# A change to a kernel

A Trainium2 kernel in Tile. Each change is traced through the code before it is run; then its result is given, and at the end why.

## The inputs

From the reference program:

~~~python
D_MODEL = 1024
BATCH = 1
SEQ = 512
DEPTH = 1
PLE_DIM = 256
ATTN_WIDTH = D_MODEL // 2
CONV_WIDTH = D_MODEL - ATTN_WIDTH
ATTN_HEAD_DIM = 64
N_ATTN_HEADS = ATTN_WIDTH // (2 * ATTN_HEAD_DIM)
ATTN_V_DIM = 2 * ATTN_HEAD_DIM
QK_COLS = N_ATTN_HEADS * 2 * ATTN_HEAD_DIM
V_COLS = N_ATTN_HEADS * ATTN_V_DIM
IN_COLS = 2 * QK_COLS + V_COLS + 2 * CONV_WIDTH
CONV_KERNEL = 31
ROPE_THETA = 10000.0
Q_BLOCK = 128
N_PEER_HEADS = 8
N_KEYS = 128
N_EXPERTS = N_KEYS * N_KEYS
PEER_TOPK = 16
PEER_QUERY_DIM = 256
PEER_HALF = PEER_QUERY_DIM // 2
PEER_CHUNK = 128
EPS = 1e-6
kernel_name = "hymba_conv_diffattn_peer_ple"
_drawn_inputs = setup_inputs
def setup_inputs(seed: int = 0) -> dict:
    key = jax.random.key(seed)
    ks = jax.random.split(key, 24)
    f32 = jnp.float32
    nrm = lambda k, shape, s: jax.random.normal(k, shape, f32) * s
    gain = lambda k, shape: 1.0 + 0.02 * jax.random.normal(k, shape, f32)
    L, D = DEPTH, D_MODEL
    return {
        "x": nrm(ks[0], (BATCH, SEQ, D), 1.0),
        "p": nrm(ks[1], (DEPTH, BATCH, SEQ, PLE_DIM), 1.0),
        "attn_norm_g": gain(ks[2], (L, D)),
        "w_in": nrm(ks[3], (L, D, IN_COLS), D ** -0.5),
        "lambda_q1": nrm(ks[4], (L, ATTN_HEAD_DIM), 0.1),
        "lambda_k1": nrm(ks[5], (L, ATTN_HEAD_DIM), 0.1),
        "lambda_q2": nrm(ks[6], (L, ATTN_HEAD_DIM), 0.1),
        "lambda_k2": nrm(ks[7], (L, ATTN_HEAD_DIM), 0.1),
        "subln_g": gain(ks[8], (L, ATTN_V_DIM)),
        "conv_w": nrm(ks[9], (L, CONV_KERNEL, CONV_WIDTH), CONV_KERNEL ** -0.5),
        "conv_b": nrm(ks[10], (L, CONV_WIDTH), 0.02),
        "conv_ln_g": gain(ks[11], (L, CONV_WIDTH)),
        "conv_ln_b": nrm(ks[12], (L, CONV_WIDTH), 0.02),
        "w_out": nrm(ks[13], (L, D, D), D ** -0.5),
        "ffn_norm_g": gain(ks[14], (L, D)),
        "peer_wq": nrm(ks[15], (L, D, N_PEER_HEADS * PEER_QUERY_DIM), D ** -0.5),
        "peer_keys": nrm(ks[16], (L, 2, N_KEYS, PEER_HALF), PEER_HALF ** -0.5),
        "peer_u": nrm(ks[17], (L, N_EXPERTS, D), D ** -0.5),
        "peer_v": nrm(ks[18], (L, N_EXPERTS, D), N_PEER_HEADS ** -0.5),
        "ple_norm_g": gain(ks[19], (L, D)),
        "ple_w_gate": nrm(ks[20], (L, D, D), D ** -0.5),
        "ple_w_proj": nrm(ks[21], (L, PLE_DIM, D), PLE_DIM ** -0.5),
        "final_norm_g": gain(ks[22], (D,)),
    }
def setup_inputs(seed=0):
    import zlib
    import numpy as np
    out = dict(_drawn_inputs(seed))
    spreads = {}
    factors = {'subln_g': 8.811,
     'conv_ln_g': 10.033,
     'conv_ln_b': 19.228,
     'ffn_norm_g': 7.935,
     'ple_norm_g': 200.0,
     'final_norm_g': 22.378}
    for name, (base, spread) in spreads.items():
        noise = np.random.default_rng([zlib.crc32(name.encode()), seed]).standard_normal(out[name].shape)
        drawn = base * np.exp(spread * noise) if base else spread * noise
        out[name] = __import__('jax').numpy.asarray(drawn.astype(out[name].dtype))
    for name, factor in factors.items():
        out[name] = (out[name] * factor).astype(out[name].dtype)
    return out
~~~

## The kernel

This version passes the check below.

~~~python
from contextlib import ExitStack
import numpy as np
import concourse.bass as bass
import concourse.tile as tile
from concourse import mybir
from concourse._compat import with_exitstack
F32 = mybir.dt.float32
F32R = mybir.dt.float32r
BF16 = mybir.dt.bfloat16
F16 = mybir.dt.float16
U32 = mybir.dt.uint32
I32 = mybir.dt.int32
AF = mybir.ActivationFunctionType
OP = mybir.AluOpType
AX = mybir.AxisListType
PSUM = bass.MemoryType.PSUM
S, D = 512, 1024
NT = S // 128
KT = D // 128
H, HD = 4, 64
TAPS = 31
NH, NK, TOPK = 8, 128, 16
HC = 2 * NH
NA = 3
TA = NA * 128
AHEAD = 24
SPILL = 16
GT = 32
NG = TA // GT
GB = 8
AQ = "sync"
GQ = "sync"
NTAP, BAT, WARM, XB = 0, 1, 12, 3
EMB0, EMBN, TAP0, TAPD = 7, 8, 4, 2
HOUT, EMB, MIX = 1, 6, 2
RATE, LATE = 1.3, 8
EVERY = 3
FIRST, STEP, PU = 12, 2, 34
ACT_EVERY = 4
GS = 16384.0
EPS = 1e-6
LAMBDA_INIT = 0.2
NEG = -3.0e38
class Stop(Exception):
    pass
def f32(ap):
    return ap.bitcast(F32)
@with_exitstack
def hymba_layer(ctx: ExitStack, tc: tile.TileContext, I, out, dbg=None, stop=None):
    nc = tc.nc
    dbg = dbg or {}
    V, A, P, T = nc.vector, nc.scalar, nc.gpsimd, nc.tensor
    def load(dst, src):
        nc.sync.dma_start(dst, src)
    def tap(name, ap):
        if name in dbg:
            nc.sync.dma_start(dbg[name], ap)
    def split(src, hi, lo):
        A.activation(hi, src, AF.Copy)
        V.tensor_tensor(lo, src, f32(hi), op=OP.subtract)
    def mm3(ps, wh, wl, xh, xl, first, last):
        T.matmul(ps, wh, xh, start=first, stop=False)
        T.matmul(ps, wh, xl, start=False, stop=False)
        T.matmul(ps, wl, xh, start=False, stop=last)
    def rsqrt(pool, v, scale, E=V):
        shape = list(v.shape)
        a, y, w = (pool.tile(shape, F32, name="rsq%d" % i, bufs=2) for i in range(3))
        V.tensor_scalar(a, v, scale, EPS, op0=OP.mult, op1=OP.add)
        V.tensor_scalar(w.bitcast(I32), a.bitcast(I32), 1, None, op0=OP.logical_shift_right)
        V.tensor_scalar(y.bitcast(I32), w.bitcast(I32), -1.0, float(0x5F3759DF), op0=OP.mult, op1=OP.add)
        for _ in range(3):
            if shape[1] == 1:
                E.scalar_tensor_tensor(w, y, a, y, op0=OP.mult, op1=OP.mult)
            else:
                E.tensor_tensor(w, y, y, op=OP.mult)
                E.tensor_tensor(w, w, a, op=OP.mult)
            E.tensor_scalar(w, w, -0.5, 1.5, op0=OP.mult, op1=OP.add)
            E.tensor_tensor(y, y, w, op=OP.mult)
        return y
    const = ctx.enter_context(tc.tile_pool(name="const", bufs=1))
    def cload(name, shape, src, pool=None):
        t = (pool or att).tile(shape, F32, name=name)
        load(t, src)
        return t
    psf = tc.alloc_tile_pool(name="psf", bufs=6, space=PSUM)
    def bank():
        return psf.tile([128, 512], F32, name="bank")
    def bank2():
        return psf.tile([128, 512], F32, name="bank2", bufs=2)
    mid = tc.alloc_tile_pool(name="mid", bufs=1)
    cH = mid.tile([128, KT, S], F32R, name="cH")
    cL = mid.tile([128, KT, S], F32R, name="cL")
    cy = mid.tile([128, 4, S], F32, name="cy")
    att = tc.alloc_tile_pool(name="att", bufs=1, side="right")
    inp = tc.alloc_tile_pool(name="inp", bufs=1)
    ones = const.tile([128, 128], F32, name="ones")
    V.memset(ones, 1.0)
    eps = const.tile([128, 1], F32, name="eps")
    V.memset(eps, EPS)
    A.activation(att.tile([128, 1], F32, name="first"), eps, AF.Identity)
    warm = bank2()
    for _ in range(WARM):
        T.matmul(warm[:, 0:128], ones, ones, start=True, stop=True)
    g1 = cload("g1", [128, KT], I["g1"])
    xTs = []
    raw0, hi0, lo0 = (inp.tile([128, KT, 128], d, name=n, bufs=b) for d, n, b in ((F32, "wraw", 3), (F32R, "whi", 2), (F32R, "wlo", 2)))
    for k in range(KT):
        if k in (0, 2):
            load(raw0[:, 2 * k:2 * k + 4], I["w_in"][16, :, 2 * k:2 * k + 4])
        xT = inp.tile([128, S], F32, name="xT", bufs=XB)
        load(xT, I["xT"][:, k])
        xTs.append(xT)
    aH = inp.tile([128, KT, S], F32R, name="aH")
    aL = inp.tile([128, KT, S], F32R, name="aL")
    for k in range(KT):
        if k in (0, 2):
            ks = slice(2 * k, 2 * k + 4)
            split(raw0[:, ks], hi0[:, ks], lo0[:, ks])
        A.activation(aH[:, k], xTs[k], AF.Identity, scale=g1[:, k:k + 1])
        V.scalar_tensor_tensor(aL[:, k], xTs[k], g1[:, k:k + 1], f32(aH[:, k]), op0=OP.mult, op1=OP.subtract)
    def weight(src, shape):
        raw = inp.tile(shape, F32, name="wraw", bufs=3)
        load(raw, src)
        hi = inp.tile(shape, F32R, name="whi", bufs=2)
        lo = inp.tile(shape, F32R, name="wlo", bufs=2)
        split(raw, hi, lo)
        return hi, lo
    def proj(i, w=None):
        hi, lo = w or weight(I["w_in"][i], [128, KT, 128])
        ps = bank()
        for k in range(KT):
            mm3(ps, hi[:, k], lo[:, k], aH[:, k], aL[:, k], k == 0, k == KT - 1)
        return ps
    PADW = TAPS - 1
    u = mid.tile([128, 4, PADW + S], F32, name="u")
    V.memset(u[:, :, 0:PADW], 0.0)
    qz = att.tile([128, H, 2, S], F32, name="qz")
    for h in range(H):
        P.memset(qz[64:128, h, 0], 0.0)
        P.memset(qz[0:64, h, 1], 0.0)
    kr = att.tile([128, H, S], F32, name="kr")
    vn = att.tile([128, NT, S], F32, name="vn")
    pgs = proj(12 + 4, (hi0, lo0))
    ident = cload("ident", [128, 128], I["ident"], const)
    iota = cload("iota", [128, 128], I["iota"].to_broadcast([128, 128]), const)
    convw = cload("convw", [128, 4, TAPS], I["convw"], mid)
    convb = cload("convb", [128, 4], I["convb"], mid)
    r1 = att.tile([128, S], F32, name="r1")
    ss = att.tile([128, NT, 2], F32, name="ss")
    for t in range(NT):
        for n in range(2):
            xt = inp.tile([128, S], F32, name="xT", bufs=XB)
            load(xt, I["x"][t * 128:t * 128 + 128, n * S:n * S + S])
            A.activation(xt, xt, AF.Square, accum_out=ss[:, t, n:n + 1])
    rn = att.tile([128, NT], F32, name="rn")
    V.tensor_tensor(rn, ss[:, :, 0], ss[:, :, 1], op=OP.add)
    rn = rsqrt(att, rn, 1.0 / D)
    rp = bank2()
    for t in range(NT):
        rb = inp.tile([128, 128], F32, name="rb", bufs=2)
        V.tensor_scalar(rb, ones, rn[:, t:t + 1], None, op0=OP.mult)
        T.matmul(rp[:, t * 128:t * 128 + 128], rb, ident, start=True, stop=True)
    A.activation(r1, rp, AF.Copy)
    for ct in range(4):
        pg = pgs if ct == 0 else proj(12 + 4 + ct)
        sg = inp.tile([128, S], F32, name="sg", bufs=2)
        V.tensor_tensor(sg, pg, r1, op=OP.mult)
        A.activation(sg, sg, AF.Sigmoid)
        pv = proj(12 + ct)
        cvr = inp.tile([128, S], F32, name="cvr", bufs=2)
        V.tensor_tensor(cvr, pv, r1, op=OP.mult)
        V.tensor_tensor(u[:, ct, PADW:], cvr, sg, op=OP.mult)
    perm = cload("perm", [128, 128], I["perm"])
    cos = cload("cos", [128, S], I["cos"])
    sin = cload("sin", [128, S], I["sin"])
    cmask = cload("cmask", [128, 128], I["cmask"])
    clng = cload("clng", [128, 4], I["clng"], mid)
    clnb = cload("clnb", [128, 4], I["clnb"], mid)
    subg = cload("subg", [128, 1], I["subg"])
    lams = cload("lams", [128, 4, HD], I["lams"].to_broadcast([128, 4, HD]))
    maskb = att.tile([128, 128], BF16, name="maskb")
    identb = att.tile([128, 128], BF16, name="identb")
    A.activation(maskb, cmask, AF.Copy)
    A.activation(identb, ident, AF.Copy)
    V.tensor_tensor(cos, cos, r1, op=OP.mult)
    V.tensor_tensor(sin, sin, r1, op=OP.mult)
    lp = att.tile([128, 2, HD], F32, name="lp")
    lam = att.tile([128, 4], F32, name="lam")
    V.tensor_tensor(lp, lams[:, 0::2], lams[:, 1::2], op=OP.mult)
    V.tensor_reduce(lam[:, 0:2], lp, axis=AX.X, op=OP.add)
    A.activation(lam[:, 0:2], lam[:, 0:2], AF.Exp)
    V.tensor_tensor(lam[:, 2:3], lam[:, 1:2], lam[:, 0:1], op=OP.subtract)
    V.tensor_scalar(lam[:, 3:4], lam[:, 2:3], -LAMBDA_INIT, None, op0=OP.add)
    nlam = lam[:, 3:4]
    V.tensor_scalar(subg, subg, 1.0 - LAMBDA_INIT, None, op0=OP.mult)
    vps = [bank() for _ in range(NT)]
    for k2 in range(KT // 2):
        hi, lo = weight(I["w_v"][k2], [128, 2, S])
        for j in range(2):
            k = 2 * k2 + j
            for t in range(NT):
                sl = slice(t * 128, t * 128 + 128)
                mm3(vps[t], aH[:, k, sl], aL[:, k, sl], hi[:, j], lo[:, j], k == 0, k == KT - 1)
    for t in range(NT):
        A.activation(vn[:, t], vps[t], AF.Identity, scale=rn[:, t:t + 1])
    def qk(h):
        for isk in range(2):
            ps = proj(4 * isk + h)
            raw = inp.tile([128, S], F32, name="qraw", bufs=2)
            A.activation(raw, ps, AF.Copy, scale=1.0 if isk else HD ** -0.5)
            pp = bank2()
            T.matmul(pp, perm, raw, start=True, stop=True)
            rot = inp.tile([128, S], F32, name="rot", bufs=2)
            V.tensor_tensor(rot, pp, sin, op=OP.mult)
            V.tensor_tensor(raw, raw, cos, op=OP.mult)
            if isk:
                V.tensor_tensor(kr[:, h], raw, rot, op=OP.add)
            else:
                for c in range(2):
                    sl = slice(c * HD, c * HD + HD)
                    V.tensor_tensor(qz[sl, h, c], raw[sl], rot[sl], op=OP.add)
    zz = att.tile([128, H, NT, 5], F32, name="zz")
    obank, un = {}, {}
    def att_scores(h, t):
        W = (t + 1) * 128
        pr = []
        for c in range(2):
            ps = bank()
            T.matmul(ps[:, :W], qz[:, h, c, t * 128:W], kr[:, h, :W], start=True, stop=False)
            T.matmul(ps[:, t * 128:W], identb, maskb, start=False, stop=True)
            nm = att.tile([128, 1], F32, name="nm", bufs=8)
            V.tensor_reduce(nm, ps[:, :W], axis=AX.X, op=OP.max, negate=True)
            p = att.tile([128, S], F32, name="p%d" % c, bufs=MIX + 2)
            A.activation(p[:, :W], ps[:, :W], AF.Exp, bias=nm, accum_out=zz[:, h, t, c:c + 1])
            pr.append(p)
        un[h, t] = pr
    def att_mix(h, t):
        W = (t + 1) * 128
        z = zz[:, h, t]
        pr = un[h, t]
        V.reciprocal(z[:, 2:4], z[:, 0:2])
        V.tensor_scalar(z[:, 4:5], z[:, 3:4], z[:, 0:1], nlam, op0=OP.mult, op1=OP.mult)
        V.scalar_tensor_tensor(pr[0][:, :W], pr[1][:, :W], z[:, 4:5], pr[0][:, :W], op0=OP.mult, op1=OP.add)
        tp = bank()
        for kb in range(t + 1):
            T.transpose(tp[:, kb * 128:kb * 128 + 128], pr[0][:, kb * 128:kb * 128 + 128], ident)
        aT = att.tile([128, S], F32, name="aT", bufs=2)
        A.activation(aT[:, :W], tp[:, :W], AF.Copy)
        un[h, t] = aT
    def att_value(h, t):
        if t == 0:
            obank[h] = bank2()
        aT = un.pop((h, t))
        for kb in range(t + 1):
            T.matmul(obank[h][:, t * 128:t * 128 + 128], aT[:, kb * 128:kb * 128 + 128],
                     vn[:, kb, h * 128:h * 128 + 128], start=kb == 0, stop=kb == t)
        if t == NT - 1:
            sub_norm(h)
    ob = {}
    def sub_norm(h):
        osb = att.tile([128, NT, 128], F32, name="osb", bufs=2)
        of = att.tile([128, NT], F32, name="of", bufs=2)
        for t in range(NT):
            A.activation(osb[:, t], obank[h][:, t * 128:t * 128 + 128], AF.Square, scale=zz[:, h, t, 2:3], accum_out=of[:, t:t + 1])
        if h < H - 1:
            of = rsqrt(att, of, 1.0 / 128, P)
        else:
            A.activation(of, of, AF.Sqrt, bias=eps, scale=1.0 / 128)
            V.reciprocal(of, of)
        V.tensor_tensor(of, of, zz[:, h, :, 2], op=OP.mult)
        V.tensor_tensor(osb, obank[h].rearrange("p (t v) -> p t v", t=NT), of[:, :, None].to_broadcast([128, NT, 128]), op=OP.mult)
        ob[h] = osb
    def head_out(h):
        tp = bank()
        for t in range(NT):
            T.transpose(tp[:, t * 128:t * 128 + 128], ob[h][:, t], ident)
        A.activation(cH[:, h], tp, AF.Identity, scale=subg)
        V.scalar_tensor_tensor(cL[:, h], tp, subg, f32(cH[:, h]), op0=OP.mult, op1=OP.subtract)
    emb = []
    def embed_load():
        pv, wv = (I[i].rearrange("(k p) n -> p k n", p=128) for i in ("pT", "wp"))
        for src in (pv, wv[:, :, 0:512], wv[:, :, 512:]):
            emb.append(inp.tile([128, KT, 128], F32, name="wraw", bufs=3).rearrange("p (k a) c -> p k (a c)", k=2))
            load(emb[-1], src)
    ed = tc.dram_tile([NT, 128, D], F32, name="e_spill")
    def embed(t, n):
        ps = bank()
        for k in range(2):
            T.matmul(ps, emb[0][:, k, t * 128:t * 128 + 128], emb[1 + n][:, k], start=k == 0, stop=k == 1)
        es = inp.tile([128, S], F32, name="cvr", bufs=2)
        A.activation(es, ps, AF.Copy)
        load(ed[t, :, n * 512:n * 512 + 512], es)
    cps = {}
    def taps(ct):
        if NTAP:
            cps[ct] = bank()
            for j in range(TAPS - NTAP, TAPS):
                dg = inp.tile([128, 128], F32, name="dg", bufs=4)
                A.activation(dg, ident, AF.Copy, scale=convw[:, ct, j:j + 1])
                T.matmul(cps[ct], dg, u[:, ct, j:j + S], start=j == TAPS - NTAP, stop=j == TAPS - 1)
    units = [(h, t) for h in range(H) for t in range(NT)]
    emb_at = list(range(EMB0, EMB0 + EMBN))
    tap_at = list(range(TAP0, TAP0 + 4 * TAPD, TAPD))
    qk(0)
    qk(1)
    for i in range(len(units) + MIX + 1):
        if i < len(units):
            h, t = units[i]
            att_scores(h, t)
            if t == 1 and h + 2 < H:
                qk(h + 2)
        if 0 <= i - MIX < len(units):
            att_mix(*units[i - MIX])
        if 0 <= i - MIX - 1:
            h, t = units[i - MIX - 1]
            att_value(h, t)
            if t == HOUT and h > 0:
                head_out(h - 1)
        if i == EMB:
            embed_load()
        if i in tap_at:
            taps(tap_at.index(i))
        if i in emb_at:
            embed(*divmod(emb_at.index(i), 2))
    for i in range(len(emb_at), 8):
        embed(*divmod(i, 2))
    head_out(H - 1)
    tap("kr", kr)
    tap("vn", vn)
    inp.release()
    att.release()
    wop = tc.alloc_tile_pool(name="wop", bufs=1, reuse_waits="tile")
    woH, woL = [], []
    for k in range(KT):
        raw = wop.tile([128, D], F32, name="woraw", bufs=2)
        load(raw, I["w_out"][k * 128:(k + 1) * 128])
        woH.append(wop.tile([128, D], F32R, name="woH%d" % k))
        woL.append(wop.tile([128, D], F32R, name="woL%d" % k))
        split(raw, woH[k], woL[k])
    for ct in range(4):
        V.tensor_scalar(cy[:, ct], u[:, ct, 0:S], convw[:, ct, 0:1], convb[:, ct:ct + 1], op0=OP.mult, op1=OP.add)
        for j in range(1, TAPS - NTAP):
            V.scalar_tensor_tensor(cy[:, ct], u[:, ct, j:j + S], convw[:, ct, j:j + 1], cy[:, ct], op0=OP.mult, op1=OP.add)
        if NTAP:
            V.tensor_tensor(cy[:, ct], cy[:, ct], cps[ct], op=OP.add)
    tap("cy", cy)
    mean = bank2()
    for ct in range(4):
        T.matmul(mean, ones, cy[:, ct], start=ct == 0, stop=ct == 3)
    mu = wop.tile([128, S], F32, name="mu")
    A.activation(mu, mean, AF.Copy, scale=1.0 / 512)
    var = bank2()
    for ct in range(4):
        V.tensor_tensor(cy[:, ct], cy[:, ct], mu, op=OP.subtract)
        sq = wop.tile([128, S], F32, name="csq", bufs=2)
        A.activation(sq, cy[:, ct], AF.Square)
        T.matmul(var, ones, sq, start=ct == 0, stop=ct == 3)
    A.activation(mu, var, AF.Sqrt, bias=eps, scale=1.0 / 512)
    V.reciprocal(mu, mu)
    for ct in range(4):
        V.tensor_tensor(cy[:, ct], cy[:, ct], mu, op=OP.mult)
        A.activation(cy[:, ct], cy[:, ct], AF.Silu, scale=clng[:, ct:ct + 1], bias=clnb[:, ct:ct + 1])
        split(cy[:, ct], cH[:, H + ct], cL[:, H + ct])
    hd = tc.dram_tile([NT, 128, D], F32, name="h1_spill")
    ad = tc.dram_tile([SPILL, 128, TA], F32, name="a_spill")
    gd = tc.dram_tile([NG, 128, NK, GT], F32, name="g_spill")
    mB = const.tile([128, D], F32, name="mB")
    bidx = const.tile([128, NH * TOPK], U32, name="bidx")
    bgate = const.tile([128, NH * TOPK], F32, name="bgate")
    mhl = tc.alloc_tile_pool(name="mhl", bufs=1, side="right", reuse_waits="tile")
    mTH = mhl.tile([128, KT, S], F32R, name="mTH")
    mTL = mhl.tile([128, KT, S], F32R, name="mTL")
    op = tc.alloc_tile_pool(name="op", bufs=2, reuse_waits="tile")
    fg = op.tile([128, D], F32, name="fg", bufs=1)
    load(fg, I["fg"].to_broadcast([128, D]))
    pss = {}
    def outp(t, n, k0, k1):
        if k0 == 0:
            pss[t, n] = bank()
        sl = slice(t * 128, t * 128 + 128)
        ns = slice(n * 512, n * 512 + 512)
        for k in range(k0, k1):
            mm3(pss[t, n], cH[:, k, sl], cL[:, k, sl], woH[k][:, ns], woL[k][:, ns], k == 0, k == KT - 1)
    ms = {}
    def norm2(t):
        sl = slice(t * 128, t * 128 + 128)
        xt = op.tile([128, D], F32, name="xt")
        load(xt, I["x"][sl])
        h1 = op.tile([128, D], F32, name="h1")
        for n in range(2):
            ns = slice(n * 512, n * 512 + 512)
            V.tensor_tensor(h1[:, ns], pss[t, n], xt[:, ns], op=OP.add)
        load(hd[t], h1)
        rs = op.tile([128, 2], F32, name="rs")
        for n in range(2):
            ns = slice(n * 512, n * 512 + 512)
            A.activation(xt[:, ns], h1[:, ns], AF.Square, accum_out=rs[:, n:n + 1])
        V.tensor_tensor(rs[:, 0:1], rs[:, 0:1], rs[:, 1:2], op=OP.add)
        inv = rsqrt(op, rs[:, 0:1], 1.0 / D)
        ms[t] = mB if t == NA else op.tile([128, D], F32, name="m")
        for n in range(2):
            ns = slice(n * 512, n * 512 + 512)
            V.scalar_tensor_tensor(ms[t][:, ns], h1[:, ns], inv, fg[:, ns], op0=OP.mult, op1=OP.mult)
    def turn(t):
        sl = slice(t * 128, t * 128 + 128)
        for g in range(2):
            tp = bank2()
            for j in range(4):
                k = 4 * g + j
                T.transpose(tp[:, j * 128:j * 128 + 128], ms[t][:, k * 128:k * 128 + 128], ident)
            tv = tp.rearrange("p (k t) -> p k t", k=4)
            ks = slice(4 * g, 4 * g + 4)
            A.activation(mTH[:, ks, sl], tv, AF.Copy)
            V.tensor_tensor(mTL[:, ks, sl], tv, f32(mTH[:, ks, sl]), op=OP.subtract)
    for k0, k1 in ((0, H - 1), (H - 1, H)):
        for t in range(NA):
            for n in range(2):
                outp(t, n, k0, k1)
    for t in range(NA):
        for n in range(2):
            outp(t, n, H, KT)
        norm2(t)
    tap("cH", f32(cH))
    for n in range(2):
        outp(NA, n, 0, KT)
    for t in range(NA):
        turn(t)
    norm2(NA)
    turn(NA)
    tap("mTH", f32(mTH))
    tap("mTL", f32(mTL))
    tap("mB", mB)
    op.release()
    wop.release()
    mid.release()
    psf.release()
    if stop == "front":
        return mhl.release()
    psu = ctx.enter_context(tc.tile_pool(name="psu", bufs=2, space=PSUM, reuse_waits="tile"))
    psr = tc.alloc_tile_pool(name="psr", bufs=6, space=PSUM, reuse_waits="tile")
    def rbank():
        return psr.tile([128, 512], F32, name="rbank")
    gap = tc.alloc_tile_pool(name="gap", bufs=AHEAD, reuse_waits="tile")
    rbp = tc.alloc_tile_pool(name="rbp", bufs=1, side="right", reuse_waits="tile")
    urp = tc.alloc_tile_pool(name="urp", bufs=2, side="right", reuse_waits="tile")
    rt = tc.alloc_tile_pool(name="rt", bufs=1, reuse_waits="tile")
    wqp = tc.alloc_tile_pool(name="wqp", bufs=2, reuse_waits="tile")
    keysT = wqp.tile([128, 2, NK], F32, name="keysT", bufs=1)
    load(keysT, I["keysT"])
    def store(pool, n):
        return (pool.tile([128, n, NH, 2, TOPK], F32, name="sv"), pool.tile([128, n, NH, 2, TOPK], U32, name="si"),
                pool.tile([128, n, NH, TOPK], F32, name="cs"), pool.tile([128, n, NH, TOPK], U32, name="ci"))
    setA, setB = store(rt, NA), store(rbp, 1)
    sB = rbp.tile([128, NH, 2, NK], F32, name="sB")
    jrep = rbp.tile([128, TOPK, 128], F16, name="jrep")
    A.activation(jrep, iota[:, 0:TOPK, None].to_broadcast([128, TOPK, 128]), AF.Copy)
    ne1 = rt.tile([128, NA, 128], F32, name="ne1")
    e1T = rt.tile([128, NA, 128], F16, name="e1T")
    e2T = rt.tile([128, NA, 128], F16, name="e2T")
    gTH = rt.tile([128, NA, 128], F16, name="gTH")
    gTL = rt.tile([128, NA, 128], F16, name="gTL")
    irep = rt.tile([128, 128, 2], F16, name="irep")
    A.activation(irep, iota[:, :, None].to_broadcast([128, 128, 2]), AF.Copy)
    def top16(src, vals, idx, n):
        scr = rbp.tile([128, 128], F32, name="tscr", bufs=2)
        V.max(vals[:, 0:8], src)
        V.max_index(idx[:, 0:8], vals[:, 0:8], src)
        V.match_replace(scr[:, :n], vals[:, 0:8], src, NEG)
        V.max(vals[:, 8:16], scr[:, :n])
        V.max_index(idx[:, 8:16], vals[:, 8:16], scr[:, :n])
    NC0, NCAND = 4 * TOPK, 4 * TOPK + 12 * 4
    def pairs(st, t, h):
        sv, si, cs, ci = st
        cand = rbp.tile([128, NCAND], F32, name="cand", bufs=2)
        V.tensor_tensor(cand[:, 0:NC0].rearrange("p (a b) -> p a b", a=4), sv[:, t, h, 0, 0:4][:, :, None].to_broadcast([128, 4, TOPK]),
                        sv[:, t, h, 1][:, None, :].to_broadcast([128, 4, TOPK]), op=OP.add)
        V.tensor_tensor(cand[:, NC0:].rearrange("p (a b) -> p a b", a=12), sv[:, t, h, 0, 4:TOPK][:, :, None].to_broadcast([128, 12, 4]),
                        sv[:, t, h, 1, 0:4][:, None, :].to_broadcast([128, 12, 4]), op=OP.add)
        top16(cand, cs[:, t, h], ci[:, t, h], NCAND)
    def decode(st, t):
        sv, si, cs, ci = st
        ef = rbp.tile([128, 3, NH * TOPK], F32, name="ef")
        s16 = rbp.tile([128, 2, TOPK, NH], F16, name="s16")
        V.tensor_copy(s16, si[:, t].rearrange("p h c j -> p c j h"))
        late, fa, fb = (rbp.tile([128, TOPK, NH], F32, name="dc%d" % i) for i in range(3))
        iu = rbp.tile([128, NH, TOPK], U32, name="iu")
        iv = iu.rearrange("p h k -> p k h")
        V.tensor_scalar(late, ci[:, t].rearrange("p h k -> p k h"), float(NC0), None, op0=OP.is_ge)
        for c in range(2):
            if c == 0:
                V.tensor_scalar(iu, ci[:, t], 4, None, op0=OP.logical_shift_right)
                V.tensor_copy(fa, iv)
                V.tensor_scalar(iu, ci[:, t], 2, None, op0=OP.logical_shift_right)
                V.scalar_tensor_tensor(fb, iv, -12.0, fa, op0=OP.add, op1=OP.subtract)
            else:
                V.tensor_scalar(iu, ci[:, t], 15, None, op0=OP.bitwise_and)
                V.tensor_copy(fa, iv)
                V.tensor_scalar(iu, ci[:, t], 3, None, op0=OP.bitwise_and)
                V.tensor_tensor(fb, iv, fa, op=OP.subtract)
            V.tensor_tensor(fb, fb, late, op=OP.mult)
            fi = rbp.tile([128, TOPK, NH], F16, name="fi")
            V.tensor_tensor(fi, fa, fb, op=OP.add)
            eq = rbp.tile([128, TOPK, TOPK, NH], F16, name="eq")
            ev = eq.rearrange("p j k h -> p j (k h)")
            V.tensor_tensor(ev, jrep, fi.rearrange("p k h -> p (k h)")[:, None, :].to_broadcast([128, TOPK, 128]), op=OP.is_equal)
            V.tensor_tensor(eq, eq, s16[:, c][:, :, None, :].to_broadcast([128, TOPK, TOPK, NH]), op=OP.mult)
            for n in (8, 4, 2):
                V.tensor_tensor(ev[:, 0:n], ev[:, 0:n], ev[:, n:2 * n], op=OP.add)
            V.tensor_tensor(ef[:, c], ev[:, 0], ev[:, 1], op=OP.add)
        gt = rbp.tile([128, NH, TOPK], F32, name="gts")
        V.tensor_tensor(gt, cs[:, t], cs[:, t, :, 0:1].to_broadcast([128, NH, TOPK]), op=OP.subtract)
        A.activation(gt, gt, AF.Exp)
        gs = rbp.tile([128, NH], F32, name="gs")
        V.tensor_reduce(gs, gt, axis=AX.X, op=OP.add)
        V.reciprocal(gs, gs)
        V.tensor_tensor(ef[:, 2].rearrange("p (k h) -> p h k", h=NH), gt, gs[:, :, None].to_broadcast([128, NH, TOPK]), op=OP.mult)
        return ef
    def decodeA(t):
        ef = decode(setA, t)
        tp = rbank()
        for c in range(3):
            T.transpose(tp[:, c * 128:c * 128 + 128], ef[:, c], ident)
        A.activation(ne1[:, t], tp[:, 0:128], AF.Copy, scale=-1.0)
        A.activation(e1T[:, t], tp[:, 0:128], AF.Copy)
        A.activation(e2T[:, t], tp[:, 128:256], AF.Copy)
        A.activation(gTH[:, t], tp[:, 256:384], AF.Copy, scale=GS)
        V.scalar_tensor_tensor(gTL[:, t], tp[:, 256:384], GS, gTH[:, t], op0=OP.mult, op1=OP.subtract)
    def routeB():
        for h in range(NH):
            for c in range(2):
                top16(sB[:, h, c], setB[0][:, 0, h, c], setB[1][:, 0, h, c], 128)
            pairs(setB, 0, h)
        ef = decode(setB, 0)
        V.tensor_copy(bgate, ef[:, 2])
        V.scalar_tensor_tensor(ef[:, 0], ef[:, 0], float(NK), ef[:, 1], op0=OP.mult, op1=OP.add)
        return ef[:, 0]
    ga = {}
    spilled = {AHEAD + EVERY * i + EVERY - 1: i for i in range(SPILL)}
    first = list(range(AHEAD)) + list(spilled)
    def up(c):
        raw = urp.tile([128, KT, 128], F32, name="uraw", bufs=3)
        load(raw, I["ut"][c])
        hi = urp.tile([128, KT, 128], F32R, name="uhi")
        lo = urp.tile([128, KT, 128], F32R, name="ulo")
        A.activation(hi, raw, AF.Copy)
        (P if c in first[:PU] else V).tensor_tensor(lo, raw, f32(hi), op=OP.subtract)
        ps = psu.tile([128, 512], F32, name="ups")
        for k in range(KT):
            mm3(ps[:, :TA], hi[:, k], lo[:, k], mTH[:, k, :TA], mTL[:, k, :TA], k == 0, k == KT - 1)
        if c in spilled:
            av = urp.tile([128, TA], F32, name="av")
            A.activation(av, ps[:, :TA], AF.Gelu)
            getattr(nc, AQ).dma_start(ad[spilled[c]], av)
        else:
            ga[c] = gap.tile([128, TA], F32, name="ga")
            A.activation(ga[c], ps[:, :TA], AF.Gelu)
    for h in range(NH):
        for c in range(2):
            raw = wqp.tile([128, KT, 128], F32, name="qraw", bufs=3)
            load(raw, I["wq"][2 * h + c])
            hi = wqp.tile([128, KT, 128], F32R, name="qhi")
            lo = wqp.tile([128, KT, 128], F32R, name="qlo")
            A.activation(hi, raw, AF.Copy)
            P.tensor_tensor(lo, raw, f32(hi), op=OP.subtract)
            ps = rbank()
            for k in range(KT):
                mm3(ps, hi[:, k], lo[:, k], mTH[:, k], mTL[:, k], k == 0, k == KT - 1)
            qT = wqp.tile([128, S], F32, name="qT")
            A.activation(qT, ps, AF.Copy)
            sp = rbank()
            for t in range(NT):
                T.matmul(sp[:, t * 128:t * 128 + 128], qT[:, t * 128:t * 128 + 128], keysT[:, c], start=True, stop=True)
            A.activation(sB[:, h, c], sp[:, NA * 128:], AF.Copy)
            for t in range(NA):
                top16(sp[:, t * 128:t * 128 + 128], setA[0][:, t, h, c], setA[1][:, t, h, c], 128)
        for t in range(NA):
            pairs(setA, t, h)
    wqp.release()
    gst = tc.alloc_tile_pool(name="gst", bufs=2, reuse_waits="tile")
    for c in first[:FIRST]:
        up(c)
    nu = FIRST
    for t in range(NA):
        decodeA(t)
        for b in range(128 // GT):
            stage = gst.tile([128, NK, GT], F32, name="stage")
            for g in range(GT // GB):
                tk = b * GT + g * GB
                if g % STEP == 0 and nu < len(first):
                    up(first[nu])
                    nu += 1
                sh = [128, GB // 2, 128, 2]
                def pairwise(v):
                    return v[:, t, tk:tk + GB].rearrange("p (g i) -> p g i", i=2)[:, :, None, :].to_broadcast(sh)
                it = irep[:, None].to_broadcast(sh)
                if g % ACT_EVERY == ACT_EVERY - 1:
                    ab = gst.tile([128, GB, 128], F16, name="ab", bufs=1)
                    for j in range(GB):
                        A.activation(ab[:, j], iota, AF.Abs, bias=ne1[:, t, tk + j:tk + j + 1])
                    o1 = gst.tile([128, GB, 128], F16, name="o1a", bufs=1)
                    A.activation(o1, ab, AF.Relu, bias=ones[:, 0:1], scale=-1.0)
                    pick1 = [o1[:, j] for j in range(GB)]
                else:
                    o1 = gst.tile(sh, F16, name="o1v")
                    V.tensor_tensor(o1, it, pairwise(e1T), op=OP.is_equal)
                    pick1 = [o1[:, j // 2, :, j % 2] for j in range(GB)]
                eq = gst.tile(sh, F16, name="eq2", bufs=1)
                o2 = gst.tile([128, 2] + sh[1:], F16, name="o2")
                V.tensor_tensor(eq, it, pairwise(e2T), op=OP.is_equal)
                V.tensor_tensor(o2[:, 0], eq, pairwise(gTH), op=OP.mult)
                V.tensor_tensor(o2[:, 1], eq, pairwise(gTL), op=OP.mult)
                for q in range(GB // 4):
                    gb = rbank()
                    for j in range(4):
                        jj = 4 * q + j
                        for i in range(2):
                            T.matmul(gb[:, j * 128:j * 128 + 128], o2[:, i, jj // 2, :, jj % 2], pick1[jj], start=i == 0, stop=i == 1)
                    t0 = g * GB + 4 * q
                    A.activation(stage[:, :, t0:t0 + 4].rearrange("p e t -> p t e"),
                                 gb.rearrange("p (t e) -> p t e", t=4), AF.Copy, scale=1.0 / GS)
            getattr(nc, GQ).dma_start(gd[t * (128 // GT) + b], stage)
    gst.release()
    rt.release()
    psr.release()
    psy = tc.alloc_tile_pool(name="psy", bufs=1, space=PSUM, reuse_waits="tile")
    def ahead(c):
        if c in spilled:
            ga[c] = gap.tile([128, TA], F32, name="ga")
            load(ga[c], ad[spilled[c]])
        else:
            up(c)
    for c in first[nu:]:
        up(c)
    eB = routeB()
    tap("bgate", bgate)
    gp = tc.alloc_tile_pool(name="gp", bufs=1, reuse_waits="tile")
    ex = tc.alloc_tile_pool(name="ex", bufs=2, reuse_waits="tile")
    xr = tc.alloc_tile_pool(name="xr", bufs=2, reuse_waits="tile")
    y = [[psy.tile([128, 512], F32, name="y%d%d" % (t, n)) for n in range(2)] for t in range(NA)]
    ba = gp.tile([128, NH * TOPK], F32, name="ba")
    bh = gp.tile([128, NH * TOPK], F32, name="bh")
    acc = gp.tile([128, D], F32, name="acc")
    gt = {}
    def down_prep(c):
        if c % 4 == 0:
            gt[c // 4] = xr.tile([128, NG, 4, GT], F32, name="gt")
            load(gt[c // 4], gd[:, :, c:c + 4, :].rearrange("g p c t -> p g c t"))
        raw = xr.tile([128, D], F32, name="vraw", bufs=3)
        load(raw, I["v"][c * 128:c * 128 + 128])
        hi = ex.tile([128, D], F32R, name="vhi")
        lo = ex.tile([128, D], F32R, name="vlo")
        split(raw, hi, lo)
        hf = xr.tile([128, TA], F32, name="hf")
        hH = ex.tile([128, TA], F32R, name="hH")
        hL = ex.tile([128, TA], F32R, name="hL")
        V.tensor_tensor(hf.rearrange("p (g t) -> p g t", g=NG), ga.pop(c).rearrange("p (g t) -> p g t", g=NG), gt[c // 4][:, :, c % 4], op=OP.mult)
        split(hf, hH, hL)
        return hi, lo, hH, hL
    def down(c, t, hi, lo, hH, hL):
        sl = slice(t * 128, t * 128 + 128)
        for w, x, l in ((hH, hi, False), (hH, lo, False), (hL, hi, True)):
            for n in range(2):
                T.matmul(y[t][n], w[:, sl], x[:, n * 512:n * 512 + 512], start=c == 0 and w is hH and x is hi,
                         stop=c == NK - 1 and l)
    def new_row():
        return gp.tile([128, D], F32, name="row", bufs=4)
    def sparse(i):
        j = i % 128
        row = new_row()
        P.indirect_dma_start(out=row, out_offset=None, in_=I["u"] if i < 128 else I["v"],
                             in_offset=bass.IndirectOffsetOnAxis(ap=bidx[:, j:j + 1], axis=0))
        if i < 128:
            scr = gp.tile([128, D], F32, name="scr")
            tc.keep_in_program_order(V.scalar_tensor_tensor(scr, row, 1.0, mB, op0=OP.mult, op1=OP.mult, accum_out=ba[:, j:j + 1]))
            if j % 32 == 31:
                js = slice(j - 31, j + 1)
                A.activation(bh[:, js], ba[:, js], AF.Gelu)
                V.tensor_tensor(bh[:, js], bh[:, js], bgate[:, js], op=OP.mult)
        elif j == 0:
            V.tensor_scalar(acc, row, bh[:, 0:1], None, op0=OP.mult)
        else:
            tc.keep_in_program_order(V.scalar_tensor_tensor(acc, row, bh[:, j:j + 1], acc, op0=OP.mult, op1=OP.add))
    def ple(t, h2, pool, pbank):
        n_ = pool.tile([128, D], F32, name="n", bufs=1)
        rs = gp.tile([128, 3], F32, name="rs2", bufs=2)
        A.activation(n_, h2, AF.Square, accum_out=rs[:, 0:1])
        V.scalar_tensor_tensor(n_, h2, rsqrt(gp, rs[:, 0:1], 1.0 / D), pg, op0=OP.mult, op1=OP.mult)
        yield
        nH, nL = (pool.tile([128, KT, 128], F32R, name=i) for i in ("nH", "nL"))
        for g in range(2):
            tp = pbank()
            for j in range(4):
                k = 4 * g + j
                T.transpose(tp[:, j * 128:j * 128 + 128], n_[:, k * 128:k * 128 + 128], ident)
            split(tp.rearrange("p (k t) -> p k t", k=4), nH[:, 4 * g:4 * g + 4], nL[:, 4 * g:4 * g + 4])
        et = pool.tile([128, D], F32, name="et", bufs=1)
        load(et, ed[t])
        yield
        for n in range(2):
            ns = slice(n * 512, n * 512 + 512)
            gps = pbank()
            for k in range(KT):
                mm3(gps, nH[:, k], nL[:, k], wgH[:, k, ns], wgL[:, k, ns], k == 0, k == KT - 1)
            sg = pool.tile([128, 512], F32, name="sg", bufs=1)
            A.activation(sg, gps, AF.Sigmoid)
            V.tensor_tensor(sg, sg, et[:, ns], op=OP.mult)
            V.tensor_tensor(h2[:, ns], h2[:, ns], sg, op=OP.add)
            A.activation(et[:, ns], h2[:, ns], AF.Square, accum_out=rs[:, 1 + n:2 + n])
            yield
        V.tensor_tensor(rs[:, 1:2], rs[:, 1:2], rs[:, 2:3], op=OP.add)
        inv = rsqrt(gp, rs[:, 1:2], 1.0 / D)
        for n in range(2):
            ns = slice(n * 512, n * 512 + 512)
            V.scalar_tensor_tensor(h2[:, ns], h2[:, ns], inv, fin[:, ns], op0=OP.mult, op1=OP.mult)
            load(out[t * 128:t * 128 + 128, ns], h2[:, ns])
        yield
    nxt = 0
    NU = NK - AHEAD
    def sched(c):
        return RATE * (c + 1 + sum(n not in spilled for n in range(AHEAD, AHEAD + min(c + 1, NU)))) - LATE
    def ups():
        return psu.tile([128, 512], F32, name="ups")
    h2 = [None] * NT
    for c in range(NK):
        if c < NU:
            ahead(AHEAD + c)
        parts = down_prep(c)
        if c == BAT:
            tc.keep_in_program_order(V.tensor_copy(bidx, eB))
        if c < NK - 2:
            for t in range(NA):
                down(c, t, *parts)
        elif c == NK - 2:
            last = parts
        while nxt < 256 and nxt < sched(c):
            sparse(nxt)
            nxt += 1
        if c == NU - 1:
            urp.release()
            rbp.release()
            mhl.release()
            tw = tc.alloc_tile_pool(name="tw", bufs=1, side="right", reuse_waits="tile")
            wgH = tw.tile([128, KT, D], F32R, name="wgH")
            wgL = tw.tile([128, KT, D], F32R, name="wgL")
            pg = tw.tile([128, D], F32, name="pg")
            load(pg, I["pg"].to_broadcast([128, D]))
            fin = tw.tile([128, D], F32, name="fin")
            load(fin, I["fin"].to_broadcast([128, D]))
        if NU <= c < NU + 2 * KT and (c - NU) % 2 == 0:
            k = (c - NU) // 2
            raw = tw.tile([128, D], F32, name="et")
            load(raw, I["wg"][k * 128:(k + 1) * 128])
            split(raw, wgH[:, k], wgL[:, k])
        if c == NU + 12:
            assert nxt == 256
            h1 = new_row()
            load(h1, hd[NA])
            V.tensor_tensor(acc, acc, h1, op=OP.add)
            tap("h2_3", acc)
            gB = ple(NA, acc, tw, ups)
            next(gB)
            for t in range(NA):
                h2[t] = new_row()
                load(h2[t], hd[t])
        if c == NU + 14:
            next(gB)
    xr.release()
    tl = tc.alloc_tile_pool(name="tl", bufs=2, reuse_waits="tile")
    gens = []
    for t in range(NA):
        down(NK - 2, t, *last)
        down(NK - 1, t, *parts)
        for n in range(2):
            ns = slice(n * 512, n * 512 + 512)
            V.tensor_tensor(h2[t][:, ns], h2[t][:, ns], y[t][n], op=OP.add)
        tap("h2_%d" % t, h2[t])
        gens.append(ple(t, h2[t], tl, ups))
    next(gens[0])
    for g in gB:
        pass
    for i in range(11):
        for t in range(NA):
            if i >= 2 * t:
                next(gens[t], None)
    tl.release()
    ex.release()
    gp.release()
    psy.release()
    gap.release()
    tw.release()
def _arrays(a):
    c = np.ascontiguousarray
    w = a["w_in"][0].reshape(KT, 128, 2560)
    t = {
        "x": c(a["x"][0]),
        "xT": c(a["x"][0].T.reshape(KT, 128, S).transpose(1, 0, 2)),
        "w_in": c(w.reshape(KT, 128, 20, 128).transpose(2, 1, 0, 3)),
        "w_v": c(w[:, :, 1024:1536].reshape(KT // 2, 2, 128, S).transpose(0, 2, 1, 3)),
        "g1": c(a["attn_norm_g"][0].reshape(KT, 128).T),
        "lams": c(np.stack([a["lambda_q1"][0], a["lambda_k1"][0], a["lambda_q2"][0], a["lambda_k2"][0]])[None]),
        "subg": c(a["subln_g"][0][:, None]),
        "convw": c(a["conv_w"][0].T.reshape(4, 128, TAPS).transpose(1, 0, 2)),
        "convb": c(a["conv_b"][0].reshape(4, 128).T),
        "clng": c(a["conv_ln_g"][0].reshape(4, 128).T),
        "clnb": c(a["conv_ln_b"][0].reshape(4, 128).T),
        "w_out": c(a["w_out"][0]),
        "fg": c(a["ffn_norm_g"]),
        "wq": c(a["peer_wq"][0].reshape(KT, 128, HC, 128).transpose(2, 1, 0, 3)),
        "keysT": c(a["peer_keys"][0].transpose(2, 0, 1)),
        "u": c(a["peer_u"][0]),
        "ut": c(a["peer_u"][0].reshape(NK, 128, KT, 128).transpose(0, 3, 2, 1)),
        "v": c(a["peer_v"][0]),
        "pg": c(a["ple_norm_g"]),
        "wg": c(a["ple_w_gate"][0]),
        "wp": c(a["ple_w_proj"][0]),
        "pT": c(a["p"][0, 0].T),
        "fin": c(a["final_norm_g"][None]),
    }
    f = np.float32
    inv = (f(1.0) / f(10000.0) ** (np.arange(32, dtype=f) * f(2.0) / f(HD))).astype(f)
    ang = np.arange(S, dtype=f)[:, None] * inv[None]
    cs, sn = np.cos(ang).T.astype(f), np.sin(ang).T.astype(f)
    t["cos"] = c(np.concatenate([cs] * 4))
    t["sin"] = c(np.concatenate([-sn, sn] * 2))
    i = np.arange(128)
    t["perm"] = (i[:, None] == (i[None] ^ 32)).astype(f)
    t["ident"] = np.eye(128, dtype=f)
    t["iota"] = i[None].astype(f)
    t["cmask"] = np.where(i[None] <= i[:, None], f(0), f(NEG)).astype(f)
    return t
def kernel(**inputs):
    import concourse.bacc as bacc
    from concourse.bass_utils import run_bass_kernel_spmd
    nc = bacc.Bacc("TRN2", target_bir_lowering=False, num_devices=1)
    arrays = _arrays({k: np.asarray(v) for k, v in inputs.items()})
    I = {k: nc.dram_tensor("in_%s" % k, v.shape, F32, kind="ExternalInput").ap() for k, v in arrays.items()}
    out = nc.dram_tensor("out_0_dram", (S, D), F32, kind="ExternalOutput").ap()
    with tile.TileContext(nc) as tc:
        hymba_layer(tc, I, out)
    r = run_bass_kernel_spmd(nc, [{"in_%s" % k: v for k, v in arrays.items()}], core_ids=[0])
    return r.results[0]["out_0_dram"].reshape(1, S, D)
~~~

## The check

Each version is built for the chip and then run in the instruction-level simulator with its race detector on. The run must end, and the outputs must be finite and agree with the reference within bounds. A version can fail by a data race, a semaphore race, a deadlock, NaN or inf, wrong values, a read of memory that it has not written, or a refusal by the build. The simulator fills memory that was never written with NaN and refuses most reads of bytes that still belong to an earlier tile. Tile gives a tile its slot at its first write; tiles of one tag take their slots in the order in which the code first writes them, while other ready work may be reordered; a deadlock over slots is found when the kernel is built.

## Change 1, to the kernel above

~~~diff
--- before.py
+++ after.py
@@ -33,7 +33,7 @@
 NTAP, BAT, WARM, XB = 0, 1, 12, 3
 EMB0, EMBN, TAP0, TAPD = 7, 8, 4, 2
 HOUT, EMB, MIX = 1, 6, 2
-RATE, LATE = 1.3, 8
+RATE, LATE = 1.4, 12
 EVERY = 3
 FIRST, STEP, PU = 12, 2, 34
 ACT_EVERY = 4
@@ -682,7 +682,7 @@
             tc.keep_in_program_order(V.scalar_tensor_tensor(acc, row, bh[:, j:j + 1], acc, op0=OP.mult, op1=OP.add))
     def ple(t, h2, pool, pbank):
         n_ = pool.tile([128, D], F32, name="n", bufs=1)
-        rs = gp.tile([128, 3], F32, name="rs2", bufs=2)
+        rs = gp.tile([128, 4], F32, name="rs2", bufs=2)
         A.activation(n_, h2, AF.Square, accum_out=rs[:, 0:1])
         V.scalar_tensor_tensor(n_, h2, rsqrt(gp, rs[:, 0:1], 1.0 / D), pg, op0=OP.mult, op1=OP.mult)
         yield
@@ -696,22 +696,26 @@
         et = pool.tile([128, D], F32, name="et", bufs=1)
         load(et, ed[t])
         yield
-        for n in range(2):
-            ns = slice(n * 512, n * 512 + 512)
-            gps = pbank()
+        cuts = (0, 512, 1024) if t != NA - 1 else (0, 512, 768, 1024)
+        for n in range(len(cuts) - 1):
+            ns = slice(cuts[n], cuts[n + 1])
+            gps = pbank()[:, 0:cuts[n + 1] - cuts[n]]
             for k in range(KT):
                 mm3(gps, nH[:, k], nL[:, k], wgH[:, k, ns], wgL[:, k, ns], k == 0, k == KT - 1)
-            sg = pool.tile([128, 512], F32, name="sg", bufs=1)
+            sg = pool.tile([128, 512], F32, name="sg", bufs=1)[:, 0:cuts[n + 1] - cuts[n]]
             A.activation(sg, gps, AF.Sigmoid)
             V.tensor_tensor(sg, sg, et[:, ns], op=OP.mult)
             V.tensor_tensor(h2[:, ns], h2[:, ns], sg, op=OP.add)
             A.activation(et[:, ns], h2[:, ns], AF.Square, accum_out=rs[:, 1 + n:2 + n])
+            V.tensor_tensor(n_[:, ns], h2[:, ns], fin[:, ns], op=OP.mult)
+            if n > 0:
+                V.tensor_tensor(rs[:, 1 + n:2 + n], rs[:, 1 + n:2 + n], rs[:, n:n + 1], op=OP.add)
             yield
-        V.tensor_tensor(rs[:, 1:2], rs[:, 1:2], rs[:, 2:3], op=OP.add)
-        inv = rsqrt(gp, rs[:, 1:2], 1.0 / D)
+        inv = rsqrt(gp, rs[:, n + 1:n + 2], 1.0 / D)
+        V.tensor_scalar(h2[:, 0:512], n_[:, 0:512], inv, None, op0=OP.mult)
+        A.activation(h2[:, 512:], n_[:, 512:], AF.Copy, scale=inv)
         for n in range(2):
             ns = slice(n * 512, n * 512 + 512)
-            V.scalar_tensor_tensor(h2[:, ns], h2[:, ns], inv, fin[:, ns], op0=OP.mult, op1=OP.mult)
             load(out[t * 128:t * 128 + 128, ns], h2[:, ns])
         yield
     nxt = 0
~~~

### Trace

1. The diff, hunk by hunk.
 - `RATE, LATE = 1.4, 12`: pacing of `sparse` calls through `sched(c)`; touches `row` tiles, `ba`, `bh`, `acc`.
 - `rs = gp.tile([128, 4], ...)`: tag `rs2`, bufs=2, one column more.
 - `cuts`: for t = 2, three column ranges (512, 256, 256) instead of two; slices of `ups` banks and of `sg`; one more `yield`.
 - New `V.tensor_tensor(n_[:, ns], h2[:, ns], fin[:, ns], op=OP.mult)`: tag `n`, bufs=1.
 - Running sum in `rs[:, 1 + n:2 + n]`, `inv` from column `n + 1`.
 - Final scaling reads `n_` and writes `h2`, half on Vector, half on Scalar with `scale=inv`.

2. Pacing. Is the `assert nxt == 256` at c = NU + 12 still met? NU = 128 - 24 = 104, so c = 116. The 104 indices 24..127 hold 16 spilled ones (26, 29, ..., 71), leaving 88. sched(116) = 1.4 * (117 + 88) - 12 = 275, above 255, so 256 calls have been made. The assert holds.

3. Could the first gather come before `bidx` is written? At c = 0, sched = 1.4 * (1 + 1) - 12 < 0. At c = 4 the indices 24..28 hold one spilled (26), so 1.4 * (5 + 4) - 12 = 0.6 and `sparse(0)` is called there. `V.tensor_copy(bidx, eB)` is traced at c = BAT = 0, and the dependency through the tile is tracked. Closed. Rows use 4 slots, each with one reader on Vector, and `h1` and `h2[t]` take theirs at c = 116 after all 256 calls. Nothing is left open there.

4. Columns of `rs`. For two cuts: n = 0 writes column 1; n = 1 writes column 2, then adds column 1 to it; `inv` reads column 2. For t = 2: columns 1, 2, 3 are written, column 2 gets column 1, column 3 gets column 2, and `inv` reads `rs[:, 3:4]`, inside 4 columns. The sum of squares is complete in each case.

5. Narrow banks. `ups()[:, 0:256]` is a 1 KiB stretch at the start of a fresh 2 KiB bank; `k == 0` starts the group with its flag, and the Trainium skill's PSUM page says a first-matmul flag clears the bits of the bank for the quadrants written. The tile has the bank to itself. `wgH[:, k, 512:768]` and `et[:, 512:768]` match in width. Closed.

6. Operands of the final scaling. `inv` is `[128, 1]`; a Copy activation with a per-partition scale is an ACTIVATE form the ScalarE page describes (scale as a `[128,1]` pointer operand). h2 * fin * inv equals the former product. The values would be right if reached.

7. Lifetime of `n_`. Previously its last reader was the block of transposes between the first and second `yield`. Now it is written again in the column loop and read by `V.tensor_scalar(h2[:, 0:512], n_[:, 0:512], ...)` and `A.activation(h2[:, 512:], n_[:, 512:], ...)` after the last column `yield`. Its tag has one slot: `n_ = pool.tile([128, D], F32, name="n", bufs=1)`, and t = 0, 1, 2 share pool `tl`. Does another token tile's `n_` come in between?

8. The generators by hand. Resumptions of a two-cut generator: 1 = norm, 2 = transposes and `et`, 3 = first columns, 4 = second columns, 5 = final scaling.
 - Before the loop: gens[0] resumption 1, then `gB` runs to its end in pool `tw`.
 - i = 0: gens[0] does 2. i = 1: gens[0] does 3.
 - i = 2: gens[0] does 4, then gens[1] (2 >= 2) does 1, which first writes its own `n_`.
 - i = 3: gens[0] does 5, the last read of its `n_`; then gens[1] does 2.
 - i = 4: gens[1] does 3, gens[2] does 1. i = 6: gens[1] does 5.
 So the first write of `n_` for t = 1 is traced at i = 2, while the last reads of `n_` for t = 0 are traced at i = 3. The same overlap returns for t = 2 against t = 1 (i = 4 against i = 6). t = 2 needs 6 resumptions and gets 7 (i = 4..10), so the added `yield` is not at fault.

9. Can the scheduler escape by running i = 3's final scaling first? The write of `n_` for t = 1, `A.activation(n_, h2, AF.Square, accum_out=rs[:, 0:1])`, waits for the only slot; other ready work may pass it. The final scaling of t = 0 needs `inv = rsqrt(gp, rs[:, n + 1:n + 2], 1.0 / D)`. That call takes tiles of tags `rsq0`, `rsq1`, `rsq2` in `gp`.

10. The order within tag `rsq0`. At i = 2 the norm of t = 1 calls `rsqrt(gp, rs[:, 0:1], ...)`; its first write is `V.tensor_scalar(a, v, scale, EPS, ...)` with `v` = the `rs[:, 0:1]` of t = 1. That column is the `accum_out` of the very activation that waits for the `n` slot. The `rsq0` tile of t = 0's final scaling is written next by the code, at i = 3. Tiles of one tag are first written in code order, so it may not be written before t = 1's, however many of its 2 slots are free.

11. The cycle, then: `n_` of t = 1 needs the slot of `n_` of t = 0; that slot is freed by the final scaling of t = 0; that needs `inv` of t = 0; that needs its `rsq0` tile; that comes after `rsq0` of t = 1; that needs `rs[:, 0:1]` of t = 1; that is written by the activation which is to write `n_` of t = 1. Every link is a data dependency, a slot, or the order of one tag, so no reordering breaks it.

12. Was this cycle absent before? The old final `rsqrt` for t = 0 also followed t = 1's in tag order, but `n_` of t = 0 was free after i = 0, so t = 1's activation could run. The added late uses of `n_` close the ring.

13. Remaining places. `gB` uses `n` in `tw`, where only one generator lives, so its prolonged `n_` meets no rival. `et` for t = 1 is loaded at i = 3 after its last use by t = 0 at i = 2. `sg` is written and read within one resumption. These hold.

14. Weighing. Pacing, column sums, bank slices and arithmetic hold. The single slot of tag `n`, held across the next token tile's first resumption, forms a closed wait that is met on every schedule and does not depend on timing. The forecast is a deadlock over slots, found while the kernel is being built.

Verdict before the run: it deadlocks (chance of passing: 4 in 100).

### Result

The version deadlocked.

~~~text
DeadlockException: Deadlock detected!
Tile n_15011 (needed by I-15013, InstActivation from kernel.py::686) is waiting for a slot of tag 'n' (without tag= or offset=, a tile's tag is its name) of pool 'tl' (bufs=1); all of that tag's slots are held by n_14829.
Tile et_15165 (needed by I-15166, InstDMACopy from kernel.py::54) is waiting for a slot of tag 'et' (without tag= or offset=, a tile's tag is its name) of pool 'tl' (bufs=1); all of that tag's slots are held by et_15065.
If the tiles on a line above must be live at the same time, raise bufs= for their tag or give some of them another tag.
  line 842, in kernel: with tile.TileContext(nc) as tc:
~~~

## Trying a fix

Steps 7 to 11 found this fault. The message's n_15011, first written by the `Square` activation of line 686, is likely token tile 1 waiting on n_14829 of tile 0. The line for et_15165 against et_15065 is likely the consequence at tile 2. Keeping the product in `h2` ends the late use of `n_` without more space.

~~~diff
--- before.py
+++ after.py
@@ -708,11 +708,11 @@
             V.tensor_tensor(h2[:, ns], h2[:, ns], sg, op=OP.add)
             A.activation(et[:, ns], h2[:, ns], AF.Square, accum_out=rs[:, 1 + n:2 + n])
-            V.tensor_tensor(n_[:, ns], h2[:, ns], fin[:, ns], op=OP.mult)
+            V.tensor_tensor(h2[:, ns], h2[:, ns], fin[:, ns], op=OP.mult)
             if n > 0:
                 V.tensor_tensor(rs[:, 1 + n:2 + n], rs[:, 1 + n:2 + n], rs[:, n:n + 1], op=OP.add)
             yield
         inv = rsqrt(gp, rs[:, n + 1:n + 2], 1.0 / D)
-        V.tensor_scalar(h2[:, 0:512], n_[:, 0:512], inv, None, op0=OP.mult)
-        A.activation(h2[:, 512:], n_[:, 512:], AF.Copy, scale=inv)
+        V.tensor_scalar(h2[:, 0:512], h2[:, 0:512], inv, None, op0=OP.mult)
+        A.activation(h2[:, 512:], h2[:, 512:], AF.Copy, scale=inv)
         for n in range(2):
             ns = slice(n * 512, n * 512 + 512)
~~~

The last readers of `n_` are the transposes again, so the next token tile's `n_` gets its slot before any final scaling, and the ring is open. The square of each column range is traced before the in-place product, a tracked write after read, and each range is multiplied once. No tile or byte is added. What remains is a fault the deadlock hid, such as the Copy with `scale=inv` or the new pacing; both look sound. Chance of passing: 90 in 100.

The patched version passed the check.

The run confirms that the deadlock is gone and that the new pacing, the narrower cuts and the Copy with `scale=inv` pass together; the patched version was not run on a chip. The patch cures the fault. It gives up one overlap: the product with `fin` now writes `h2`, so it waits for the `Square` activation's read, where the product into `n_` did not.

## Why change 1 failed

The stated rule for tiles decides the case: tiles of one tag are first written in code order, and other ready work may not change that. The final scaling of t = 0 therefore cannot take its `rsq0` tile before t = 1 has taken its own. Before the change the last readers of `n_` were the transposes, traced before the next token tile's norm, so the single slot of tag `n` was free in time.

On a chip. The build stops while the instructions are being ordered, so no program exists and nothing reaches a chip.

The trace in hindsight. The forecast was right. Steps 8 to 11 decided it: the resumptions counted by hand, and the `rsq0` order that shuts the escape asked about in step 9. One detail of step 3 needs correcting: it gives `BAT` as 0, but `NTAP, BAT, WARM, XB = 0, 1, 12, 3` sets it to 1, so `V.tensor_copy(bidx, eB)` is traced at c = 1. That is still before the first `sparse` call at c = 4, so its conclusion stands. The other numbers recount: 88 unspilled, 275 at c = 116, 0.6 at c = 4, and 6 resumptions of 7 for t = 2.

Step 13 rightly found `et` in order by the code; its appearance in the message is likely a consequence of the blocked t = 1, not a second cause. The patched version keeps `RATE, LATE = 1.4, 12`, the narrower cuts and the split final scaling, so its pass agrees with steps 2 to 6.

To carry over. When a change adds a late read of a tile whose tag has no slot to spare, place its new last read against the first write of the next tile that needs that slot, and check whether that read depends on that same write, by data or through the code order of another tag.
